# A change to a kernel

A Trainium2 kernel in raw Bass. Each change is traced through the code before it is run; then its result is given, and at the end why.

## The inputs

From the reference program:

~~~python
D_MODEL = 1024
BATCH = 1
SEQ = 256
DEPTH = 1
CHUNK = 64
Q_BLOCK = 128
HEAD_DIM = 64
D_MIX = D_MODEL
SB_HEADS = 8
SB_WIDTH = SB_HEADS * HEAD_DIM
RW_WIDTH = D_MIX - SB_WIDTH
RW_HEADS = RW_WIDTH // HEAD_DIM
DECAY_LORA = 64
AAA_LORA = 64
GATE_LORA = 128
RW_PROJ = 3 * RW_WIDTH + DECAY_LORA + AAA_LORA + GATE_LORA
PROJ_WIDTH = 3 * SB_WIDTH + RW_PROJ
D_FF = 2816
FFN_HALF = 0.5
RMS_EPS = 1e-6
LNX_EPS = 64e-5
GRID_W = 64
CTX_LEN = 256
EPS = 1e-6
N_HEADS = 8
HEAD_DIM_2 = D_MODEL // 16
QK_W = N_HEADS * 2 * HEAD_DIM_2
V_W = N_HEADS * 2 * HEAD_DIM_2
ATTN_SCALE = HEAD_DIM_2 ** -0.5
ROT_FREQS = HEAD_DIM_2 // 4
ROPE_BASE = 10000.0
LAMBDA_STD = 0.1
F_GROUPS = 4
F_GROUP_DIM = D_MODEL // 8
F_W = F_GROUPS * F_GROUP_DIM
Q_OFF = 0
K_OFF = Q_OFF + QK_W
V_OFF = K_OFF + QK_W
F_OFF = V_OFF + V_W
GA_OFF = F_OFF + F_W
GF_OFF = GA_OFF + D_MODEL
PROJ_W = GF_OFF + D_MODEL
N_GROUPS = 4
EXPERTS_PER_GROUP = 4
N_EXPERTS = N_GROUPS * EXPERTS_PER_GROUP
def setup_inputs(seed=0):
    out = dict(first_inputs(seed))
    for name, value in second_inputs(seed + 1).items():
        if name != "x":
            out[name + "_2"] = value
    return out
def setup_inputs(seed=0):
    import zlib
    import numpy as np
    out = dict(_drawn_inputs(seed))
    spreads = {}
    factors = {'sb_q_norm': 3.624,
     'sb_k_norm': 3.914,
     'rw_w2': 5.597,
     'rw_a0': 3.681,
     'rw_k_k': 4.615,
     'rw_k_a': 3.308,
     'rw_ln_w': 3.91,
     'rw_ln_b': 8.0,
     'norm_ffn2': 3.319,
     'b_mod_2': 3.524,
     'norm1_g_2': 8.0,
     'norm2_g_2': 6.545,
     'lam_q1_2': 64.0,
     'lam_k1_2': 64.0,
     'lam_q2_2': 5.192,
     'lam_k2_2': 4.702,
     'subln_g_2': 8.0,
     'b_router_group_2': 8.0,
     'b_router_expert_2': 8.0,
     'final_g_2': 8.106}
    for name, (base, spread) in spreads.items():
        noise = np.random.default_rng([zlib.crc32(name.encode()), seed]).standard_normal(out[name].shape)
        drawn = base * np.exp(spread * noise) if base else spread * noise
        out[name] = __import__('jax').numpy.asarray(drawn.astype(out[name].dtype))
    for name, factor in factors.items():
        out[name] = (out[name] * factor).astype(out[name].dtype)
    return out
~~~

## The kernel

This version passes the check below. Parts that the changes do not touch are left out, as marked.

~~~python
from contextlib import ExitStack
import numpy as np
import concourse.bass as bass
from concourse import mybir
P = 128
F32 = mybir.dt.float32
F32R = mybir.dt.float32r
U32 = mybir.dt.uint32
ACT = mybir.ActivationFunctionType
ALU = mybir.AluOpType
AX_X = mybir.AxisListType.X
T = 256
TT = T // P
D = 1024
KT = D // P
D_FF = 2816
FFC = D_FF // 256
# ... lines 18 to 109 left out
def build(nc, a, out):
    ctx = ExitStack()
    with ctx:
        shared = {
            "act_mix": [("tanh_w", 1), ("sig_g", 1), ("sig_w", 4), ("sig_a", 4), ("decays", 3), ("w_end", 1),
# ... lines 115 to 121 stand in the diff
                       ("gram_b", 4), ("gram_k", 4)],
            "pe_rms": [("sbo_ms", 2), ("y_mean", 2), ("y_var", 2)],
            "pe_tail": [("dft_1", 4), ("dft_2", 2), ("heads_ss", 4), ("logits", 1), ("places", 1), ("moe_sum", 1),
                        ("final_gain", 1)],
                        "dve_mix": [("cum", 2), ("kk_raw", 4), ("bonus_prod", 1), ("kk_unit", 1), ("b_bar", 1), ("k_bar", 1),
# ... lines 127 to 133 stand in the diff
                                  ("root", 2, ("n1", "n2", "n3", "ctx", "n4", "n5", "n6")),
                                  ("scaled", 2, ("n1", "n2", "n3", "ctx", "n4", "n5")),
                                  ("turned", 4, ("n1", "n2", "n3", "ctx", "n4", "n5")),
                                  ("cols_a", 4, ("n2", "ctx", "n4", "n5")),
                                  ("cols_v", 4, ("n2", "ctx", "n4", "n5")),
                                  ("hi", 8, ("n1", "n3")), ("lo", 8, ("n1", "n3")),
# ... lines 140 to 146 left out
        for group, events in shared.items():
            count = 0
            for name, n in events:
                base[name] = (group, count)
                count += n
        def S(name):
            group = base.get(name, (name, 0))[0]
            if group not in sems:
                sems[group] = ctx.enter_context(nc.semaphore(group))
            return sems[group]
        def W(name, n):
            before = base.get(name, (name, 0))[1]
            return S(name), n + before if before else n
        def sb(name, shape):
            return ctx.enter_context(nc.sbuf_tensor(name, shape, F32))
# ... lines 162 to 169 left out
        hall, hall_r = with_r("hall", [P, 2, KT, T])
        gb = sb("gb", [P, 2, D])
# ... lines 172 to 174 left out
        ps = ctx.enter_context(nc.psum_tensor("ps", [P, 8, 512], F32))
# ... lines 176 to 181 left out
        def A(blk, n=1024, off=0):
            return arena[:, blk * 1024 + off:blk * 1024 + off + n]
        def AR(blk, n=1024, off=0):
            return arena_r[:, blk * 1024 + off:blk * 1024 + off + n]
# ... lines 186 to 188 left out
        def slot(n):
            return ring[:, (n % RING) * SLOT:(n % RING + 1) * SLOT]
        def cols(n):
            return slot(n).rearrange("p (k n) -> p k n", k=KT)
# ... lines 193 to 199 stand in the diff
        def n_split(n):
            return n if n < N_WIN else n - (N_FFN2 - N_WIN)
        def hi_cols(n):
            return hi(n).rearrange("p (k n) -> p k n", k=KT)
        def lo_cols(n):
            return lo(n).rearrange("p (k n) -> p k n", k=KT)
        def hi_rows(n):
            return hi(n).rearrange("p (k n) -> p k n", k=2)
        def lo_rows(n):
            return lo(n).rearrange("p (k n) -> p k n", k=2)
# ... lines 210 to 212 left out
        norm_after = {"n2": ("x1_done", 4), "n3": ("x2_done", 4), "n4": ("x3_done", 4), "n5": ("x4_done", 4)}
        N_FFN1 = 0
        N_WIN = N_FFN1 + 3 * FFC
        N_WOUT = N_WIN + 13
        N_FFN2 = N_WOUT + 4
        N_WIN2 = N_FFN2 + 3 * FFC
        N_GATES = N_WIN2 + 14
        N_FO = N_WIN2 + 22
        N_AO = N_FO + 2
        N_O2 = N_AO + 4
        N_EXP = N_O2 + 4
# ... lines 224 to 235 left out
        wmod, wmod_2 = ([A(j, 2048).rearrange("p (k n) -> p k n", k=KT) for j in js] for js in ((0, 2), (4, 6)))
        mod_acc, mod_acc_2, ctx_acc = A(4, 4096), A(8, 2048), A(10, 2048)
        mod_prod = [A(2, 2048).rearrange("p (k n) -> p k n", k=KT)] * 2
        sg = A(19).rearrange("p (b n) -> p b n", b=2)
        hid, hid_lo, hid_hi = (m.rearrange("p (b f n) -> p b f n", b=2, f=2) for m in (A(20), AR(20), AR(12)))
# ... lines 241 to 261 left out
        mix = [tiles(26), tiles(2)]
# ... lines 263 to 274 left out
        both_hi, both_lo = AR(23, 4096).rearrange("p (c k n) -> p c k n", c=2, k=KT), hall_r
# ... lines 276 to 278 left out
        f_t, four_t = tiles(14), tiles(14)
        ga, gf = (A(j, 2048).rearrange("p (k n) -> p k n", k=8) for j in (15, 17))
        rope_raw, rope_sh = ([A(j + g, 512).rearrange("p (f n) -> p f n", f=2) for g in range(2)] for j in (19, 21))
        probs = [A(19 + j).rearrange("p (i n) -> p i n", i=2) for j in range(4)]
        att = [A(23 + j).rearrange("p (t n) -> p t n", t=TT) for j in range(2)]
        att_t = [tiles(j) for j in range(2)]
        heads = A(25, 2048).rearrange("p (h n) -> p h n", h=8)
# ... lines 286 to 295 stand in the diff
        pick, pick_g = (A(3, 256, j).rearrange("p (t n) -> p t n", t=TT) for j in (0, 256))
        pick_t = A(3, 256, 512).rearrange("p (t n) -> p t n", t=TT)
        pos_tab, gate_tab = A(4, 132), A(4, 132, 132)
        n_rounds = A(4, 1, 264)
# ... lines 300 to 302 left out
        def banks(b0):
            return ps[:, b0:b0 + 2, :].rearrange("p b (f n) -> p (b f) n", f=2)
# ... lines 305 to 313 left out
        def _(sp):
            def load(n, src, it=None, per=0):
                if n >= RING:
                    sp.wait_ge(*W("w_used", at(n - RING + 1, it, per)))
                view = slot(n).rearrange("p (k n) -> p k n", k=src.shape[1])
# ... lines 319 to 323 left out
            def ffn(n0, tag):
                def chunk(i, it=None):
                    load(n0 + n_gate(i), c256(tag + "_gate", at(i, it, 2)), it, 6)
                    load(n0 + n_up(i), c256(tag + "_up", at(i, it, 2)), it, 6)
                    if i >= 1:
                        load(n0 + n_down(i - 1), r256(tag + "_down", at(i - 1, it, 2)), it, 6)
# ... lines 330 to 336 left out
                load(n0 + n_down(FFC - 1), r256(tag + "_down", FFC - 1))
# ... lines 338 to 342 left out
            for c in range(4):
                load(N_WOUT + c, r256("w_out", c))
            ffn(N_FFN2, "ffn2")
            W2_ORDER = (4, 5, 6, 7, 0, 1, 2, 3) + tuple(range(8, 22))
            for j, c in enumerate(W2_ORDER):
                load(N_WIN2 + j, c256("w_in_2", c))
            for c in range(2):
                load(N_FO + c, w_four[:, :, c * 512:(c + 1) * 512])
            for c in range(4):
                load(N_AO + c, c256("w_attn_out_2", c))
            for c in range(4):
                load(N_O2 + c, r256("w_out_2", c))
# ... lines 355 to 373 left out
        def _(pool):
# ... lines 375 to 404 left out
            pool.wait_ge(*W("w_used", N_FFN1 + 3 * FFC))
# ... lines 406 to 425 left out
            pool.wait_ge(*W("w_used", N_FFN2))
            modulate("2", wmod_2, 4, 0, [(mod_prod, ctx_acc), (wmod_2, mod_acc_2)])
            pool.wait_ge(*W("x4_done", 4))
# ... lines 429 to 432 left out
        def _(pe):
            def weight(n, it=None, per=0):
                pe.wait_ge(*W(f"w_in_slot{n % RING}", at(16 * (n // RING + 1), it, 16 * per // RING)))
            def split_weight(n, it=None, per=0):
                pe.wait_ge(*W("w_lo", at(n_split(n) + 1, it, per)))
            def mm(out_, lhsT, rhs, start=True, stop=True, group=False):
                return pe.matmul(out_, lhsT, rhs, start=start, stop=stop, skip_group_check=group)
            def norm_transposes(tag, b0=0, src=None):
                for t in range(TT):
                    pe.wait_ge(*W(tag + "_scaled", t + 1))
                    for k in range(KT):
                        m = pe.transpose(ps[:, b0 + k // 2, (k % 2) * T + t * P:(k % 2) * T + (t + 1) * P],
                                         (xn if src is None else src)[:, t, k * P:(k + 1) * P], ident)
                        if t == TT - 1 and k % 2:
                            m.then_inc(S(tag + "_turned"), 1)
# ... lines 448 to 450 left out
            def mm3(out_, w, h, start=True, stop=True, group=False):
                for i, j in ((0, 0), (1, 0), (0, 1)):
                    m = pe.matmul(out_, w[i], h[j], start=start and i + j == 0, stop=stop and j == 1,
                                  skip_group_check=group)
                return m
            def ffn(n0, tag):
                def half(n, bank, it, first=False):
                    split_weight(n, it, 6)
                    for f in range(2):
                        for k in range(KT):
                            if first and f == 0:
                                pe.wait_ge(*W(tag_of_norm[tag] + "_lo", k + 1))
                            m = mm3(ps[:, bank, f * T:(f + 1) * T],
                                    [w[:, k, f * P:(f + 1) * P] for w in (hi_cols(n), lo_cols(n))],
                                    [h_hi[:, k, :], h_lo[:, k, :]], start=k == 0, stop=k == KT - 1)
                    m.then_inc(S("w_used"), 1)
                def down(i, it=None):
                    n = n0 + n_down(i)
                    split_weight(n, it, 6)
                    pe.wait_ge(*W(tag + "_hidden", at(i + 1, it, 2)))
                    for f in range(2):
                        for t in range(TT):
                            for h in range(2):
                                m = mm3(ps[:, 4 + 2 * t + h, :],
                                        [z[:, i % 2, f, t * P:(t + 1) * P] for z in (hid_hi, hid_lo)],
                                        [w[:, f, h * 512:(h + 1) * 512] for w in (hi_rows(n), lo_rows(n))],
                                        start=i == 0 and f == 0, stop=i == FFC - 1 and f == 1, group=True)
                    m.then_inc(S("w_used"), 1)
                def chunk(i, it=None):
                    if i >= 2:
                        pe.wait_ge(*W(tag + "_silu", at(i - 1, it, 2)))
                    half(n0 + n_gate(i), 2 * (i % 2), it, i == 0)
                    if i >= 2:
                        pe.wait_ge(*W(tag + "_hidden", at(i - 1, it, 2)))
                    half(n0 + n_up(i), 2 * (i % 2) + 1, it)
# ... lines 486 to 494 left out
                if n0 == N_FFN2:
                    pe.wait_ge(*W("mod_kept_2", 16))
                    pe.wait_ge(*W("f2_hidden", FFC))
# ... lines 498 to 504 stand in the diff
                        for t in range(TT):
                            for h in range(2):
                                m = mm(ps[:, 4 + 2 * t + h, :], lhs(2 * c + f)[:, t * P:(t + 1) * P],
                                       rows(n0 + c)[:, f, h * 512:(h + 1) * 512],
                                       start=c == 0 and f == 0, stop=c == 3 and f == 1, group=True)
                    m.then_inc(S("w_used"), 1)
# ... lines 511 to 515 left out
            norm_transposes("n1", 4)
# ... lines 517 to 533 left out
            norm_transposes("n2")
            normed("n2")
            h_t = hall[:, 1]
            def project(j, token_major=False):
                n = N_WIN + j
                weight(n)
                if j >= 4:
                    pe.wait_ge(*W("win_copied", j - 3))
                for f in range(2):
                    for k in range(KT):
                        if token_major:
                            m = mm(ps[:, j % 4, f * 256:(f + 1) * 256], h_t[:, k, f * P:(f + 1) * P],
                                   cols(n)[:, k, :], start=k == 0, stop=k == KT - 1)
                        else:
                            m = mm(ps[:, j % 4, f * T:(f + 1) * T], cols(n)[:, k, f * P:(f + 1) * P], h_t[:, k, :],
                                   start=k == 0, stop=k == KT - 1)
                m.then_inc(S("w_used"), 1)
            lora_w, lora_a, lora_g = small_w["w2"], small_w["a2"], small_w["g2"]
            def four(b0, f, sem):
                for k in range(4):
                    m = f(ps[:, b0 + k // 2, (k % 2) * T:(k % 2 + 1) * T], k)
                    if k % 2:
                        m.then_inc(S(sem), 1)
# ... lines 557 to 579 left out
            def by_token(src, b0, sem):
                for t in range(TT):
                    for k in range(4):
                        m = pe.transpose(ps[:, b0 + t, k * P:(k + 1) * P], src[:, k, t * P:(t + 1) * P], ident)
                    m.then_inc(S(sem), 1)
# ... lines 585 to 603 left out
            def gram(src, t, b0, sem):
                for h in range(8):
# ... lines 606 to 609 left out
                    if h % 4 == 3:
                        m.then_inc(S(sem), 1)
# ... lines 612 to 661 left out
            def inv(level, t, what):
                for h in range(8):
# ... lines 664 to 666 left out
                    for q in range(2):
                        half = slice(q * CH, (q + 1) * CH)
# ... lines 669 to 690 left out
            for c in range(NCH):
                t, base = c // 2, (c % 2) * CH
                rows_ = slice(base, base + CH)
# ... lines 694 to 726 left out
            pe.wait_ge(*W("y_kept", 4))
            four(4, lambda o, k: mm(o, head_mean, y_rw[:, k, :]), "y_mean")
            pe.wait_ge(*W("y_sq", 2))
# ... lines 730 to 736 stand in the diff
            pe.wait_ge(*W("mod_cols", 3))
            pe.wait_ge(*W("f2_hidden", FFC))
            norm_transposes("ctx", 0, ctx_x)
            def product(j, group, part=slice(0, 2)):
                n = N_WIN2 + j
                split_weight(n)
                if j >= 2:
                    pe.wait_ge(*W("w2_copied", j - 1))
                b0 = 2 * (j % 2)
                if group == "v":
                    for t in range(4):
                        for k in range(KT):
                            m = mm3(ps[:, b0 + t // 2, (t % 2) * 256:(t % 2 + 1) * 256],
                                    [z[:, t // 2, k, (t % 2) * P:(t % 2 + 1) * P] for z in (both_hi, both_lo)],
                                    [hi_cols(n)[:, k, :], lo_cols(n)[:, k, :]], start=k == 0, stop=k == KT - 1)
                else:
                    for f in range(2):
                        for k in range(KT):
                            if group == "k":
                                o = ps[:, b0 + f, part.start * T:part.stop * T]
                                h = [z[:, part, k, :] for z in (both_hi, both_lo)]
                            else:
                                o = ps[:, b0, f * T:(f + 1) * T]
                                h = [z[:, 1, k, :] for z in (both_hi, both_lo)]
                            m = mm3(o, [w[:, k, f * P:(f + 1) * P] for w in (hi_cols(n), lo_cols(n))], h,
                                    start=k == 0, stop=k == KT - 1)
                if part.stop == 2:
                    m.then_inc(S("w_used"), 1)
            pe.wait_ge(*W("ctx_lo", 1))
            for j in range(2):
                product(j, "k", slice(0, 1))
            norm_transposes("n4", 4)
            pe.wait_ge(*W("n4_lo", 1))
            for j in range(2):
                product(j, "k", slice(1, 2))
# ... lines 772 to 784 left out
            pe.wait_ge(*W("lam_prod", 1))
            mm(ps[:, 1, 0:2], ones, small[:, 34:36]).then_inc(S("lam_sum"), 1)
            def weights_by_key(h):
                for t in range(TT):
# ... lines 789 to 793 left out
                    m.then_inc(S("att_turned"), 1)
# ... lines 795 to 818 left out
            pe.wait_ge(*W("dft_mid", 4))
            dft_n = C("dft_n").rearrange("p (t c n) -> p t c n", t=TT, c=2)
            for g in range(4):
                for t in range(TT):
                    for c in range(2):
                        m = mm(ps[:, 2 + g // 2, (g % 2) * T:(g % 2 + 1) * T], dft_mid[:, t, g, c * P:(c + 1) * P],
                               dft_n[:, t, c, :], start=t == 0 and c == 0, stop=t == 1 and c == 1)
                if g % 2:
                    m.then_inc(S("dft_2"), 1)
            pe.wait_ge(*W("heads_sq", 2))
            for h in range(8):
# ... lines 830 to 855 stand in the diff
            for t in range(TT):
                for k in range(KT):
                    mm(ps[:, 0, 32 * t:32 * t + 20], hall[:, 1, k, t * P:(t + 1) * P], w_route[:, k, :],
                       start=k == 0, stop=False)
                m = mm(ps[:, 0, 32 * t:32 * t + 20], ones[0:1, :], row_f[:, 1024:1044], start=False)
# ... lines 861 to 870 left out
            pe.wait_ge(*W("x4_done", 4))
            for b in range(4):
                m = mm(ps[:, 4 + b, :], zero_blk, cst[:, 0:512], stop=False, group=True)
            m.then_inc(S("gathered"), 1)
            def scatter(i):
# ... lines 876 to 878 left out
                for t in range(TT):
                    for h in range(2):
                        m = mm(ps[:, 4 + 2 * t + h, :], pick_t[:, t, :], y_e[:, h * 512:(h + 1) * 512], start=False,
                               stop=False, group=True)
# ... lines 883 to 885 left out
            with pe.Fori(0, n_r * (E // 2)) as i:
                pe.wait_ge(*W("picked", i + 1))
                for k in range(KT):
# ... lines 889 to 896 left out
                for e in range(2):
                    for w in range(2):
                        for c in range(2):
                            n = N_EXP + 4 * e + 2 * w + c
                            weight(n, i, 12)
                            for k in range(KT):
                                m = mm(ps[e * SLOTS:(e + 1) * SLOTS, w, c * 256:(c + 1) * 256],
                                       h_sel[:, k, e * SLOTS:(e + 1) * SLOTS], cols(n)[:, k, :], start=k == 0,
                                       stop=k == KT - 1)
                            m.then_inc(S("w_used"), 1)
# ... lines 907 to 916 left out
                for e in range(2):
                    for c in range(2):
                        n = N_EXP + 8 + 2 * e + c
                        weight(n, i, 12)
                        for f in range(2):
                            for h in range(2):
                                m = mm(ps[e * SLOTS:(e + 1) * SLOTS, 2 + h, :],
                                       hs_t[:, 2 * c + f, e * SLOTS:(e + 1) * SLOTS],
                                       rows(n)[:, f, h * 512:(h + 1) * 512], start=c == 0 and f == 0,
                                       stop=c == 1 and f == 1, group=True)
                        m.then_inc(S("w_used"), 1)
            scatter(n_r * (E // 2)).then_inc(S("moe_sum"), 1)
            for h in range(2):
                m = mm(ps[:, h, :], ones[0:1, :], row_f[:, h * 512:(h + 1) * 512])
            m.then_inc(S("final_gain"), 1)
        @block.scalar
        def _(act):
            def f(out_, in_, func, **kw):
                return act.activation(out_, in_, func, **kw)
# ... lines 936 to 945 left out
            def norm_cols(tag, gain, shift=None, b0=0, c=1):
                for k in range(4, 8):
                    act.wait_ge(*W(tag + "_turned", k // 2 + 1))
                    f(hall[:, c, k, :], ps[:, b0 + k // 2, (k % 2) * T:(k % 2 + 1) * T], ACT.Identity,
                      scale=gain(k), bias=shift(k) if shift else 0.0).then_inc(S(tag + "_cols_a"), 1)
# ... lines 951 to 955 left out
            def split(n, it=None, per=0):
                act.wait_ge(*W(f"w_in_slot{n % RING}", at(16 * (n // RING + 1), it, 16 * per // RING)))
                if n >= HI_RING:
                    act.wait_ge(*W("w_used", at(n - HI_RING + 1, it, per)))
                f(hi(n), slot(n), ACT.Copy).then_inc(S("w_hi"), 1)
# ... lines 961 to 976 left out
            def ffn(n0, tag):
                def chunk(i, it=None):
                    act.wait_ge(*W("w_used", at(n0 + n_gate(i) + 1, it, 6)))
# ... lines 980 to 992 left out
            for g in range(2):
                for h in range(2):
                    bank = 1 + h if g == 0 else (3 if h == 0 else 0)
                    act.wait_ge(*W("gates_summed", 2 * g + h + 1))
                    f(gb[:, g, h * 512:(h + 1) * 512], ps[:, bank, :], ACT.Copy).then_inc(S("gates_kept"), 1)
# ... lines 998 to 1002 left out
            def copy_out(j):
                act.wait_ge(*W("w_used", N_WIN + j + 1))
# ... lines 1005 to 1015 left out
                f(o, bank, ACT.Copy).then_inc(S("win_copied"), 1)
# ... lines 1017 to 1036 left out
            f(w_end, w_in_.rearrange("p k (c n) -> p k c n", n=CH)[:, :, :, CH - 1], ACT.Copy).then_inc(
# ... lines 1038 to 1041 left out
            for h in range(2):
                act.wait_ge(*W("lora_g", h + 1))
                f(g_rw[:, 2 * h:2 * h + 2, :], ps[:, 4 + h, :].rearrange("p (f n) -> p f n", f=2),
                  ACT.Copy).then_inc(S("g_copied"), 1)
# ... lines 1046 to 1057 left out
            for t in range(TT):
                act.wait_ge(*W("b_turned", t + 1))
                f(b_tok[:, t, :], ps[:, 4 + t, :], ACT.Copy).then_inc(S("b_tok"), 1)
# ... lines 1061 to 1067 left out
            for t in range(TT):
                act.wait_ge(*W("k_turned", t + 1))
                f(k_tok[:, t, :], ps[:, 6 + t, :], ACT.Copy).then_inc(S("k_tok"), 1)
# ... lines 1071 to 1102 left out
            for level in range(6):
                for t in range(TT):
# ... lines 1105 to 1109 left out
                    f(inv_x[:, 8 * t:8 * t + 8, :], ps[:, t, :].rearrange("p (i n) -> p i n", n=CH),
                      ACT.Copy).then_inc(S("x_kept"), 1)
            for c in range(NCH):
# ... lines 1113 to 1115 left out
                f(rhs_z[rows_, c % 2, :], ps[rows_, 0, :], ACT.Copy).then_inc(S("rhs_kept"), 1)
                act.wait_ge(*W("rec_y", c + 1))
                f(y_rw[:, :, c * CH:(c + 1) * CH], ps[:, 2 + c % 2, 0:256].rearrange("p (k n) -> p k n", k=4),
                  ACT.Copy).then_inc(S("y_kept"), 1)
# ... lines 1120 to 1126 left out
            for n in range(HI_RING):
                split(N_FFN2 + n)
# ... lines 1129 to 1137 left out
            def mod(j, k):
                return modc[:, 8 * j + k:8 * j + k + 1]
            def high(c, tag):
                act.wait_ge(*W(tag + "_cols_v", 4))
                act.wait_ge(*W(tag + "_cols_a", 4))
                f(both_hi[:, c], hall[:, c], ACT.Copy).then_inc(S(tag + "_high"), 1)
            split(N_WIN2)
            act.wait_ge(*W("mod_cols", 3))
            norm_cols("ctx", lambda k: mod(5, k), lambda k: mod(4, k), 0, 0)
            high(0, "ctx")
            split(N_WIN2 + 1)
            norm("n4")
            split(N_WIN2 + 2)
            norm_cols("n4", lambda k: mod(1, k), lambda k: mod(0, k), 4)
            high(1, "n4")
            halves = lambda b: ps[:, b, :].rearrange("p (f n) -> p f n", f=2)
            for j in range(22):
                act.wait_ge(*W("w_used", N_WIN2 + j + 1))
                b0 = 2 * (j % 2)
                if j < 4:
                    f(k_all[:, 2 * j:2 * j + 2, 0:T], ps[:, b0:b0 + 2, 0:T], ACT.Copy)
                if j < 8:
                    if j >= 2:
                        act.wait_ge(*W("roped", j - 1))
                    f(rope_raw[j % 2], ps[:, b0:b0 + 2, T:2 * T] if j < 4 else halves(b0),
                      ACT.Copy).then_inc(S("w2_copied"), 1)
                elif j < 12:
                    f(v_all[:, :, (j - 8) * 256:(j - 7) * 256], banks(b0), ACT.Copy).then_inc(S("w2_copied"), 1)
                else:
                    o = f_t if j < 14 else ga if j < 18 else gf
                    first = 2 * ((j - 12) % 2 if j < 14 else (j - 14) % 4)
                    f(o[:, first:first + 2, :], halves(b0), ACT.Copy).then_inc(S("w2_copied"), 1)
                if j + HI_RING < 22:
                    if j + HI_RING == 14:
                        act.wait_ge(*W("roped", 8))
                    split(N_WIN2 + j + HI_RING)
# ... lines 1174 to 1183 left out
            def keep_head(h):
                act.wait_ge(*W("att_o", h + 1))
                f(heads[:, h, :], ps[:, 1, 0:T], ACT.Copy).then_inc(S("heads_kept"), 1)
# ... lines 1187 to 1189 left out
            for h in range(8):
                if h + 1 < 8:
                    attend(h + 1)
                for t in range(TT):
                    act.wait_ge(*W("att_turned", 2 * h + t + 1))
                    if h >= 2 and t == 0:
                        act.wait_ge(*W("att_o", h - 1))
                    f(att_t[h % 2][:, :, t * P:(t + 1) * P], ps[:, 2 + t, :].rearrange("p (k n) -> p k n", k=4),
                      ACT.Copy).then_inc(S("att_t"), 1)
                if h:
                    keep_head(h - 1)
            keep_head(7)
            act.dma_start(w_route[:, :, 0:4], a["w_router_group_2"].rearrange("(k p) n -> p k n", p=P)).then_inc(
                S("route_in"), 16)
# ... lines 1204 to 1209 stand in the diff
                    f(dft_mid[:, t, 2 * g:2 * g + 2, :], halves(4 + 2 * t + g), ACT.Copy).then_inc(S("dft_mid"), 1)
            act.wait_ge(*W("heads_kept", 8))
            for j in range(2):
                f(heads_sq[:, 4 * j:4 * j + 4, :], heads[:, 4 * j:4 * j + 4, :], ACT.Square).then_inc(
                    S("heads_sq"), 1)
            for g in range(2):
                act.wait_ge(*W("dft_2", g + 1))
# ... lines 1217 to 1229 stand in the diff
            f(rt(7, 8), rt(6, 8), ACT.Exp).then_inc(S("route_exp"), 1)
            act.wait_ge(*W("route_diff", 1))
            f(rt(9, 2), rt(8, 2), ACT.Exp).then_inc(S("route_exp"), 1)
            act.wait_ge(*W("y_kept_v", 1))
            act.sem_inc(S("y_kept_a"), 1)
            act.wait_ge(*W("rounds", 1))
            n_r = act.value_load(n_rounds[0:1, 0:1].bitcast(U32), min_val=1, max_val=4)
            with act.Fori(0, n_r * (E // 2)) as i:
                act.wait_ge(*W("gathered", i * 2 + 3))
                for k in range(4, 8):
                    f(h_sel[:, k, :], ps[:, 1, (k - 4) * P:(k - 3) * P], ACT.Identity, scale=mod(3, k),
                      bias=mod(2, k)).then_inc(S("h_sel_a"), 1)
                for e in range(2):
                    half = slice(e * SLOTS, (e + 1) * SLOTS)
                    act.wait_ge(*W("w_used", i * 12 + (N_EXP + 4 * e + 2)))
                    f(hs[half, :], ps[half, 0, :], ACT.Silu).then_inc(S("hs_silu"), 1)
                act.wait_ge(*W("hs_turned", i + 1))
                f(hs_t, ps[:, 2, :].rearrange("p (k n) -> p k n", k=4), ACT.Copy).then_inc(S("hs_t"), 1)
                act.wait_ge(*W("w_used", i * 12 + (N_EXP + 12)))
                f(y_e[:, 0:512], ps[:, 2, :], ACT.Copy).then_inc(S("y_kept_a"), 1)
            act.wait_ge(*W("x5_done", 4))
            for t in range(TT):
                f(gated[:, t, :], x[:, t, :], ACT.Square, accum_out=ssum[:, t:t + 1]).then_inc(S("n6_ss"), 1)
# ... lines 1253 to 1256 left out
        def _(v):
            steps = [0]
            def link(ins):
                steps[0] += 1
                ins.then_inc(S("v_step"), 1)
                v.wait_ge(*W("v_step", steps[0]))
# ... lines 1263 to 1269 left out
            def split(n, it=None, per=0):
                v.wait_ge(*W("w_hi", at(n_split(n) + 1, it, per)))
                tt(lo(n), slot(n), hi(n), ALU.subtract).then_inc(S("w_lo"), 1)
            def norm_cols_lo(tag, gain):
                for k in range(KT):
                    v.wait_ge(*W(tag + "_hi", (k // 2 + 1) * 2))
                    stt(h_lo[:, k, :], ps[:, 4 + k // 2, (k % 2) * T:(k % 2 + 1) * T], gain(k), h_hi[:, k, :],
                        ALU.mult, ALU.subtract).then_inc(S(tag + "_lo"), 1)
            def norm_cols(tag, gain, shift=None, b0=0, c=1):
                for k in range(4):
                    v.wait_ge(*W(tag + "_turned", k // 2 + 1))
                    src = ps[:, b0 + k // 2, (k % 2) * T:(k % 2 + 1) * T]
                    o = hall[:, c, k, :]
                    if shift:
                        m = ts(o, src, gain(k), shift(k), ALU.mult, ALU.add)
                    else:
                        m = ts(o, src, gain(k), None, ALU.mult)
                    m.then_inc(S(tag + "_cols_v"), 1)
            def add_rows(tag, used, scale):
                v.wait_ge(*W("w_used", used))
                for t in range(TT):
                    for h in range(2):
                        s = slice(h * 512, (h + 1) * 512)
                        stt(x[:, t, s], ps[:, 4 + 2 * t + h, :], scale, x[:, t, s], ALU.mult, ALU.add).then_inc(
                            S(tag), 1)
            def products(tag, j, it=None):
                v.wait_ge(*W(f"wmod_in{j % 2}_{tag}", at(16 * (j // 2 + 1), it, 16 * MOD_PER_IT[tag] // 2)))
                w = (wmod if tag == "1" else wmod_2)[j % 2]
                if tag == "2":
                    if j:
                        v.wait_ge(*W("mod_kept_2", at(2 * j - 1, it, 2 * MOD_PER_IT[tag])))
                    for k in range(KT):
# ... lines 1302 to 1305 left out
                for k in range(KT):
# ... lines 1307 to 1310 left out
            def ffn(n0, tag):
                def chunk(i, it=None):
# ... lines 1313 to 1315 left out
                    v.wait_ge(*W("w_used", at(n0 + n_up(i) + 1, it, 6)))
                    v.wait_ge(*W(tag + "_silu", at(i + 1, it, 2)))
                    if i >= 2:
                        v.wait_ge(*W("w_used", at(n0 + n_down(i - 2) + 1, it, 6)))
# ... lines 1320 to 1326 left out
                    tt(h_low, h, h_high, ALU.subtract).then_inc(S(tag + "_hidden"), 1)
# ... lines 1328 to 1380 left out
            tt(sig_w, cum, sig_w, ALU.subtract).then_inc(S("cum"), 1)
# ... lines 1382 to 1431 left out
            for sem, ab, rb, b0 in (("gram_b", ab_t, rb_t, 0), ("gram_k", ak_t, rk_t, 4)):
                for j in range(4):
                    v.wait_ge(*W(sem, j + 1))
                    src = ps[:, b0 + j, :].rearrange("p (i w n) -> p i w n", w=2, n=CH)
                    for w, o, mask in ((0, ab, "strict"), (1, rb, "incl")):
                        tt(o[:, 4 * j:4 * j + 4, :], src[:, :, w, :],
                           C(mask).unsqueeze(1).broadcast_to([P, 4, CH]), ALU.mult).then_inc(S(sem + "_masked"), 1)
# ... lines 1439 to 1487 left out
            for j in range(2):
                v.wait_ge(*W("y_mean", j + 1))
                tt(y_c[:, 2 * j:2 * j + 2, :], y_rw[:, 2 * j:2 * j + 2, :],
                   ps[:, 4 + j, :].rearrange("p (f n) -> p f n", f=2), ALU.subtract).then_inc(S("y_centred"), 1)
# ... lines 1492 to 1498 left out
            tt(mix[1], y_n, g_rw, ALU.mult).then_inc(S("rw_out"), 1)
# ... lines 1500 to 1512 left out
            split(N_WIN2)
            add_rows("x3_done", N_FFN2 + 3 * FFC, 0.5)
            def mod(j, k):
                return modc[:, 8 * j + k:8 * j + k + 1]
            l0 = VEC_AT["lam_q1_2"][0]
            tt(small[:, 34:36], vec[:, l0:l0 + 2], vec[:, l0 + 2:l0 + 4], ALU.mult).then_inc(S("lam_prod"), 1)
            ts(small[:, 44:45], V("subln_g_2"), 1.0 - LAM_INIT, None, ALU.mult).then_inc(S("head_gain"), 1)
            v.wait_ge(*W("mod_cols", 3))
            def low(c, tag):
                v.wait_ge(*W(tag + "_high", 1))
                tt(both_lo[:, c], hall[:, c], both_hi[:, c], ALU.subtract).then_inc(S(tag + "_lo"), 1)
            norm_cols("ctx", lambda k: mod(5, k), lambda k: mod(4, k), 0, 0)
            low(0, "ctx")
            split(N_WIN2 + 1)
            norm_rows("n4")
            split(N_WIN2 + 2)
            norm_cols("n4", lambda k: mod(1, k), lambda k: mod(0, k), 4)
# ... lines 1530 to 1532 left out
            for j in range(8):
                if j:
                    split(N_WIN2 + j + 2)
# ... lines 1536 to 1554 left out
            for j in range(10, 22):
                split(N_WIN2 + j)
# ... lines 1557 to 1562 left out
            def combine(n):
# ... lines 1564 to 1568 left out
                if n >= 4:
                    v.wait_ge(*W("att_turned", n - 3))
# ... lines 1571 to 1576 left out
            v.wait_ge(*W("lam_exp", 1))
            link(tt(small[:, 45:46], small[:, 33:34], small[:, 32:33], ALU.subtract))
            link(ts(small[:, 45:46], small[:, 45:46], -LAM_INIT, None, ALU.add))
            for n in range(16):
# ... lines 1581 to 1586 stand in the diff
                v.wait_ge(*W("heads_root", 2 * j + 2))
                hr = heads_rms[:, 4 * j:4 * j + 4, :]
# ... lines 1589 to 1604 stand in the diff
                else:
                    v.wait_ge(*W("w_used", used))
                for t in range(TT):
                    for h in range(2):
                        s = slice(h * 512, (h + 1) * 512)
                        link(tt(gated[:, t, s], ps[:, 4 + 2 * t + h, :], gb[:, gate, s], ALU.mult))
                        tt(x[:, t, s], x[:, t, s], gated[:, t, s], ALU.add).then_inc(S(tag), 1)
            add_gated("x4_done", 0, N_O2 + 4)
            norm_rows("n5")
            norm_cols("n5", lambda k: mod(3, k), lambda k: mod(2, k))
            r16 = lambda j: rt(j).rearrange("p (t e) -> p t e", t=TT)
            r4 = lambda j: rt(j, 8).rearrange("p (t e) -> p t e", t=TT)
            r1 = lambda j: rt(j, 2)
            b16 = lambda m: m.unsqueeze(2).broadcast_to([P, TT, 16])
            b4 = lambda m: m.unsqueeze(2).broadcast_to([P, TT, 4])
            rev16 = C("rev").unsqueeze(1).broadcast_to([P, TT, 16])
            rev4 = C("rev")[:, 0:4].unsqueeze(1).broadcast_to([P, TT, 4])
# ... lines 1622 to 1632 left out
            tt(r4(6), r4(0), b4(r1(2)), ALU.subtract).then_inc(S("route_max"), 1)
# ... lines 1634 to 1637 left out
            link(ts(rt(11, 8), rt(3, 8), 1.0, BIG, ALU.subtract, ALU.mult))
# ... lines 1639 to 1644 left out
            tt(r1(8), r1(15), r1(12), ALU.subtract).then_inc(S("route_diff"), 1)
# ... lines 1646 to 1658 left out
            link(ts(rt(21), rt(4), 1.0, 1e6, ALU.subtract, ALU.mult))
# ... lines 1660 to 1675 left out
            def build_picks(i):
                for t in range(TT):
                    for e in range(2):
                        p_ = pos_tab[:, bass.ds(i * 4 + (2 * e + t), 1)]
                        g_ = gate_tab[:, bass.ds(i * 4 + (2 * e + t), 1)]
                        s = slice(e * SLOTS, (e + 1) * SLOTS)
# ... lines 1682 to 1689 left out
            with v.Fori(0, n_r * (E // 2)) as i:
                v.wait_ge(*W("gathered", i * 2 + 2))
                for k in range(4):
                    ts(h_sel[:, k, :], ps[:, 0, k * P:(k + 1) * P], mod(3, k), mod(2, k), ALU.mult,
                       ALU.add).then_inc(S("h_sel_v"), 1)
                for e in range(2):
                    half = slice(e * SLOTS, (e + 1) * SLOTS)
                    v.wait_ge(*W("w_used", i * 12 + (N_EXP + 4 * e + 4)))
                    v.wait_ge(*W("hs_silu", i * 2 + (e + 1)))
                    tt(hs[half, :], hs[half, :], ps[half, 1, :], ALU.mult).then_inc(S("hs"), 1)
                v.wait_ge(*W("pick_turned", i + 1))
                v.tensor_copy(pick_t, ps[:, 3, 0:T].rearrange("p (t n) -> p t n", t=TT)).then_inc(S("pick_t"), 1)
                build_picks(i + 1)
                v.wait_ge(*W("w_used", i * 12 + (N_EXP + 12)))
                v.tensor_copy(y_e[:, 512:1024], ps[:, 3, :]).then_inc(S("y_kept_v"), 1)
            add_gated("x5_done", 1, sem="moe_sum")
            v.wait_ge(*W("final_gain", 1))
            for t in range(TT):
                v.wait_ge(*W("n6_root", t + 1))
                link(v.reciprocal(rstd[:, t:t + 1], rstd[:, t:t + 1]))
                stt(xn[:, t, :].rearrange("p (b n) -> p b n", b=2), x[:, t, :].rearrange("p (b n) -> p b n", b=2),
                    rstd[:, t:t + 1], ps[:, 0:2, :], ALU.mult, ALU.mult).then_inc(S("final"), 1)
def kernel(**inputs):
# ... lines 1713 to 1725 left out
~~~

## The check

Each version is built for the chip and then run in the instruction-level simulator with its race detector on. The run must end, and the outputs must be finite and agree with the reference within bounds. A version can fail by a data race, a semaphore race, a deadlock, NaN or inf, wrong values, a read of memory that it has not written, or a refusal by the build. The simulator fills memory that was never written with NaN and refuses most reads of bytes that still belong to an earlier tile.

## Change 1, to the kernel above

~~~diff
--- before.py
+++ after.py
@@ -115,7 +115,7 @@
                         ("kk_sq", 1), ("g_copied", 2), ("kk_norm", 1), ("q_sq", 1), ("b_tok", 2), ("k_sq", 1),
                         ("q_root", 1), ("k_tok", 2), ("k_root", 1)],
             "act_rms": [("sbo_sq", 2), ("sbo_root", 1), ("y_sq", 2), ("y_root", 1)],
-            "act_tail": [("dft_mid", 4), ("heads_sq", 2), ("four_t", 2), ("heads_root", 4), ("gates_sig", 2),
+            "act_tail": [("dft_mid", 4), ("heads_sq", 2), ("heads_root", 4), ("gates_sig", 2), ("heads_hi", 2), ("y_mix_hi", 4),
                          ("route_exp", 2)],
             "pe_mix": [("lora_w", 2), ("lora_a", 2), ("lora_g", 2), ("kk_ms", 2), ("bonus_sum", 2),
                        ("v_turned", 2), ("b_turned", 2), ("k_turned", 2), ("q_ms", 2), ("k_ms", 2),
@@ -127,7 +127,7 @@
                         ("arz", 4), ("bonus_v", 1), ("v_tok", 4), ("qz", 2), ("kn", 1), ("gram_b_masked", 8),
                         ("gram_k_masked", 8)],
             "dve_out": [("sb_out", 4), ("y_centred", 2), ("rw_out", 1)],
-            "dve_tail": [("lam_prod", 1), ("head_gain", 1), ("heads_normed", 2), ("y_four", 2), ("y_mix", 4),
+            "dve_tail": [("lam_prod", 1), ("head_gain", 1), ("y_four", 2), ("y_mix", 4),
                          ("route_max", 1), ("route_diff", 1), ("chosen", 1), ("tables", 10), ("rounds", 1)],
         }
         for what, count, tags in (("ss", 2, ("n1", "n2", "n3", "ctx", "n4", "n5", "n6")),
@@ -193,7 +193,8 @@
         def rows(n):
             return slot(n).rearrange("p (k n) -> p k n", k=2)
         def hi(n):
-            blocks = (15, 13, 17) if n < N_WIN2 else (15, 0, 17) if n < N_GATES else (19, 0, 21)
+            blocks = (15, 13, 17) if n < N_WIN2 else (15, 0, 17) if n < N_GATES else (
+                (19, 0, 21) if n < N_FO else (11, 21, 6))
             return AR(blocks[n % HI_RING], SLOT)
         def lo(n):
             return ring_r[:, (n % RING) * SLOT:(n % RING + 1) * SLOT]
@@ -286,10 +287,13 @@
         heads_sq = A(23, 2048).rearrange("p (h n) -> p h n", h=8)
         heads_rms = A(19, 2048).rearrange("p (h n) -> p h n", h=8)
         dft_mid = A(2, 2048).rearrange("p (t g n) -> p t g n", t=TT, g=4)
+        four_hi, four_lo = (AR(j).rearrange("p (k n) -> p k n", k=4) for j in (13, 14))
+        heads_hi, heads_lo, y_mix_hi, y_mix_lo = (AR(j, 2048).rearrange("p (k n) -> p k n", k=8)
+                                                  for j in (23, 25, 2, 4))
         y_mix = A(4, 2048).rearrange("p (k n) -> p k n", k=8)
         gated = A(6, 2048).rearrange("p (t n) -> p t n", t=TT)
         SLOTS = 64
-        w_route, row_f = A(9, 160).rearrange("p (k n) -> p k n", k=KT), A(10, 1044)[0:1, :]
+        w_route, row_f = A(9, 160).rearrange("p (k n) -> p k n", k=KT), A(9, 1044, 160)[0:1, :]
         h_sel = A(0).rearrange("p (k n) -> p k n", k=KT)
         hs, hs_t = A(1, 512), A(1, 512, 512).rearrange("p (k n) -> p k n", k=4)
         y_e = A(2)
@@ -498,7 +502,7 @@
                     mod_columns(0, mod_acc_2)
                     mod_columns(32, ctx_acc).then_inc(S("mod_sums"), 1)
                 down(FFC - 1)
-            def out_rows(n0, lhs, tag):
+            def out_rows(n0, lhs):
                 for c in range(4):
                     weight(n0 + c)
                     for f in range(2):
@@ -730,7 +734,7 @@
             four(6, lambda o, k: mm(o, head_mean, sq[:, k, :]), "y_var")
             pe.wait_ge(*W("rw_out", 1))
             pe.wait_ge(*W("y_centred", 2))
-            out_rows(N_WOUT, lambda k: mix[k // 4][:, k % 4, :], "wout")
+            out_rows(N_WOUT, lambda k: mix[k // 4][:, k % 4, :])
             norm_transposes("n3", 4)
             ffn(N_FFN2, "f2")
             pe.wait_ge(*W("ctx_scaled", 2))
@@ -830,26 +834,40 @@
                 m = mm(ps[:, 4 + h // 2, (h % 2) * T:(h % 2 + 1) * T], ones, heads_sq[:, h, :])
                 if h % 2:
                     m.then_inc(S("heads_ss"), 1)
-            pe.wait_ge(*W("four_t", 2))
+            pe.wait_ge(*W("four_lo", 2))
             pe.wait_ge(*W("heads_kept", 8))
             for c in range(2):
-                weight(N_FO + c)
-                w = slot(N_FO + c).rearrange("p (k n) -> p k n", k=4)
+                split_weight(N_FO + c)
+                w = [z.rearrange("p (k n) -> p k n", k=4) for z in (hi(N_FO + c), lo(N_FO + c))]
                 for m_ in range(4):
                     for k in range(4):
-                        m = mm(ps[:, 2 * c + m_ // 2, (m_ % 2) * T:(m_ % 2 + 1) * T], w[:, k, m_ * P:(m_ + 1) * P],
-                               four_t[:, k, :], start=k == 0, stop=k == 3)
+                        m = mm3(ps[:, 2 * c + m_ // 2, (m_ % 2) * T:(m_ % 2 + 1) * T],
+                                [z[:, k, m_ * P:(m_ + 1) * P] for z in w], [four_hi[:, k, :], four_lo[:, k, :]],
+                                start=k == 0, stop=k == 3)
                 m.then_inc(S("w_used"), 1)
-            pe.wait_ge(*W("heads_normed", 2))
             for c in range(4):
-                weight(N_AO + c)
+                n = N_AO + c
+                split_weight(n)
                 for f in range(2):
                     for k in range(KT):
-                        m = mm(ps[:, 4 + c, f * T:(f + 1) * T], cols(N_AO + c)[:, k, f * P:(f + 1) * P],
-                               heads[:, k, :], start=k == 0, stop=k == KT - 1)
+                        if c == 0 and f == 0:
+                            pe.wait_ge(*W("heads_lo", k // 4 + 1))
+                        m = mm3(ps[:, 4 + c, f * T:(f + 1) * T],
+                                [w[:, k, f * P:(f + 1) * P] for w in (hi_cols(n), lo_cols(n))],
+                                [heads_hi[:, k, :], heads_lo[:, k, :]], start=k == 0, stop=k == KT - 1)
                 m.then_inc(S("w_used"), 1)
-            pe.wait_ge(*W("y_mix", 4))
-            out_rows(N_O2, lambda k: y_mix[:, k, :], "o2")
+            for c in range(4):
+                n = N_O2 + c
+                split_weight(n)
+                pe.wait_ge(*W("y_mix_lo", c + 1))
+                for f in range(2):
+                    for t in range(TT):
+                        for h in range(2):
+                            m = mm3(ps[:, 4 + 2 * t + h, :],
+                                    [y[:, 2 * c + f, t * P:(t + 1) * P] for y in (y_mix_hi, y_mix_lo)],
+                                    [w[:, f, h * 512:(h + 1) * 512] for w in (hi_rows(n), lo_rows(n))],
+                                    start=c == 0 and f == 0, stop=c == 3 and f == 1, group=True)
+                m.then_inc(S("w_used"), 1)
             norm_transposes("n5")
             normed("n5")
             pe.wait_ge(*W("route_in", 48))
@@ -1204,6 +1222,8 @@
             act.dma_start(w_route[:, :, 4:20], a["w_router_expert_2"].rearrange("(k p) n -> p k n", p=P)).then_inc(
                 S("route_in"), 16)
             act.dma_start(row_f, a["rows"][:, 0:1044]).then_inc(S("route_in"), 16)
+            split(N_FO)
+            act.wait_ge(*W("att_turned", 16))
             for t in range(TT):
                 for g in range(2):
                     act.wait_ge(*W("dft_1", 2 * t + g + 1))
@@ -1217,13 +1237,28 @@
                 if g == 0:
                     act.wait_ge(*W("dft_mid", 4))
                 f(four_t[:, 2 * g:2 * g + 2, :], halves(2 + g), ACT.Copy).then_inc(S("four_t"), 1)
+                act.wait_ge(*W("four_t", g + 1))
+                f(four_hi[:, 2 * g:2 * g + 2, :], four_t[:, 2 * g:2 * g + 2, :], ACT.Copy).then_inc(S("four_hi"), 1)
             act.wait_ge(*W("att_a", 16))
+            split(N_FO + 1)
             for j in range(4):
                 act.wait_ge(*W("heads_ss", j + 1))
                 f(heads_rms[:, 2 * j:2 * j + 2, :], halves(4 + j), ACT.Sqrt, scale=1.0 / P,
                   bias=EPS_COL).then_inc(S("heads_root"), 1)
             for m in (gf, ga):
                 f(m, m, ACT.Sigmoid).then_inc(S("gates_sig"), 1)
+            for n in range(N_AO, N_O2):
+                split(n)
+                if n == N_AO:
+                    for j in range(2):
+                        s4 = slice(4 * j, 4 * j + 4)
+                        act.wait_ge(*W("heads_normed", j + 1))
+                        f(heads_hi[:, s4, :], heads[:, s4, :], ACT.Copy).then_inc(S("heads_hi"), 1)
+            for c in range(4):
+                s2 = slice(2 * c, 2 * c + 2)
+                split(N_O2 + c)
+                act.wait_ge(*W("y_mix", c + 1))
+                f(y_mix_hi[:, s2, :], y_mix[:, s2, :], ACT.Copy).then_inc(S("y_mix_hi"), 1)
             norm("n5")
             norm_cols("n5", lambda k: mod(3, k), lambda k: mod(2, k))
             act.wait_ge(*W("route_max", 1))
@@ -1581,6 +1616,12 @@
                 combine(n)
                 if n + 2 < 16:
                     row_max(n + 2)
+            split(N_FO)
+            for g in range(2):
+                v.wait_ge(*W("four_hi", g + 1))
+                tt(four_lo[:, 2 * g:2 * g + 2, :], four_t[:, 2 * g:2 * g + 2, :], four_hi[:, 2 * g:2 * g + 2, :],
+                   ALU.subtract).then_inc(S("four_lo"), 1)
+            split(N_FO + 1)
             v.wait_ge(*W("heads_kept", 8))
             v.wait_ge(*W("head_gain", 1))
             for j in range(2):
@@ -1589,16 +1630,29 @@
                 link(v.reciprocal(hr, hr))
                 ho = heads[:, 4 * j:4 * j + 4, :]
                 stt(ho, ho, small[:, 44:45], hr, ALU.mult, ALU.mult).then_inc(S("heads_normed"), 1)
+                if j:
+                    split(N_AO)
+                v.wait_ge(*W("heads_hi", j + 1))
+                tt(heads_lo[:, 4 * j:4 * j + 4, :], ho, heads_hi[:, 4 * j:4 * j + 4, :], ALU.subtract).then_inc(
+                    S("heads_lo"), 1)
             v.wait_ge(*W("gates_sig", 2))
             for c in range(2):
                 v.wait_ge(*W("w_used", N_FO + c + 1))
                 tt(y_mix[:, 4 * c:4 * c + 4, :], gf[:, 4 * c:4 * c + 4, :], banks(2 * c), ALU.mult).then_inc(
                     S("y_four"), 1)
+            split(N_AO + 1)
+            split(N_AO + 2)
             for c in range(4):
                 s2 = slice(2 * c, 2 * c + 2)
+                if c == 0:
+                    split(N_AO + 3)
                 v.wait_ge(*W("w_used", N_AO + c + 1))
                 link(tt(ga[:, s2, :], ga[:, s2, :], ps[:, 4 + c, :].rearrange("p (f n) -> p f n", f=2), ALU.mult))
                 tt(y_mix[:, s2, :], y_mix[:, s2, :], ga[:, s2, :], ALU.add).then_inc(S("y_mix"), 1)
+                split(N_O2 + c)
+                v.wait_ge(*W("y_mix_hi", c + 1))
+                tt(y_mix_lo[:, s2, :], y_mix[:, s2, :], y_mix_hi[:, s2, :], ALU.subtract).then_inc(
+                    S("y_mix_lo"), 1)
             def add_gated(tag, gate, used=None, sem=None):
                 if sem:
                     v.wait_ge(*W(sem, 1))
~~~

### Trace

1. The diff in order.
   - Group `act_tail` drops `four_t` and gains `heads_hi` (2) and `y_mix_hi` (4). `dve_tail` drops `heads_normed`.
   - `hi()` takes blocks (11, 21, 6) from N_FO on.
   - New views: `four_hi` in block 13, `four_lo` 14, `heads_hi` 23-24, `heads_lo` 25-26, `y_mix_hi` 2-3, `y_mix_lo` 4-5. `row_f` moves to block 9 at offset 160.
   - `out_rows` loses its tag argument.
   - TensorE: the N_FO, N_AO and N_O2 products become `mm3` with split weights. The `y_mix` wait of 4 becomes `y_mix_lo` c+1 inside the loop.
   - ScalarE: splits of N_FO through N_O2+3, plus the three high-part copies.
   - VectorE: the matching weight splits and the low parts.

2. Chunk numbers: FFC = 11, so N_WIN = 33, N_WOUT = 46, N_FFN2 = 50, N_WIN2 = 83, N_GATES = 97, N_FO = 105, N_AO = 107, N_O2 = 111, N_EXP = 115. `n_split(105)` = 105-17 = 88. The earlier splits cover 0..32 and 50..104, which is 88 splits, so waiting `w_lo` at 89 is exact. ScalarE issues 105, 106, 107..110, 111..114. VectorE issues 105, 106, 107 (at j = 1), 108, 109, 110 (at c = 0), then 111..114. Both are in order, so every `w_hi` and `w_lo` count names its own chunk.

3. Do the grouped semaphores still count in issue order? ScalarE increments `dft_mid`, `heads_sq`, `heads_root`, `gates_sig`, `heads_hi`, `y_mix_hi`, `route_exp`, as listed. `four_t` is interleaved with others but now has a semaphore of its own. `heads_normed` is also its own, and `y_four` then `y_mix` remain ordered in `dve_tail`. Bases and order agree.

4. Do the high-part blocks collide? Mod 3, chunk 105 goes to 11-12, 106 to 21-22, 107 to 6-7, 108 to 11-12, 109 to 21-22, 110 to 6-7, 111 to 11-12, 112 to 21-22, 113 to 6-7, 114 to 11-12.
   - Reuse waits `w_used` at n-2, meaning the product of n-3 is done.
   - Chunk 106 covers `probs[2]` and `probs[3]`, and ScalarE first waits `att_a` 16.
   - `row_f` ends at block 10 offset 180, clear of block 11. Its former place would have reached block 11.
   - `gated` (6-7) is written only after `w_used` N_O2+4 = 115.
   - The definitions of the attention operands are left out, so blocks 6, 11 and 13 are not settled further. ScalarE's writes there come after `keep_head(7)`, which waits `att_o` 8.

5. Are the low parts in place legally? `four_lo` overlays `four_t`, `heads_lo` overlays `heads` and `y_mix_lo` overlays `y_mix`, each element onto itself. Each subtract waits for the matching high copy, `four_hi` g+1, `heads_hi` j+1 or `y_mix_hi` c+1, so ScalarE has finished reading. `heads_hi` replaces `heads_sq`, whose readers finished with `heads_ss`: the roots precede `heads_normed`, and ScalarE's copy waits for that. `y_mix_hi` overlays `dft_mid`, last read for `dft_2`. These close.

6. Is there a cycle among the waits?
   - `four_lo` needs `four_hi`, which needs `dft_2`, issued by TensorE before its `four_lo` wait.
   - Split 107 needs `w_used` 105, already met. `heads_hi` then needs `heads_normed` 1, and VectorE reaches that after `heads_root` 2.
   - Split 108 needs `w_used` 106, 109 needs 107 and 110 needs 108, the first AO chunk, which uses only 107.
   - VectorE performs 108, 109 and 110 before it waits for AO results, so all four AO chunks can run.
   - Split 111 needs `w_used` 109, 112 needs 110, 113 needs 111 and 114 needs 112. The last is the first O2 chunk, which needs `w_lo` for 111 and `y_mix_lo` 1, both supplied in VectorE's c = 0 trip.

   No circular wait appears in the printed lines.

7. The PSUM banks at the AO to O2 change. AO chunk c writes `ps[:, 4 + c, ...]`: banks 4, 5, 6, 7 for c = 0..3. VectorE reads them one per trip with `ga[:, s2, :], ps[:, 4 + c, :]`. The O2 product writes `ps[:, 4 + 2 * t + h, :]`, which for t, h in 0..1 is banks 4, 5, 6 and 7, already in its first chunk with `start=c == 0 and f == 0`. What keeps the O2 writes behind VectorE's reads? Previously it was `pe.wait_ge(*W("y_mix", 4))`, which covered all four reads. That line is gone.

8. Running the first trip:
   - VectorE at c = 0 waits `w_used` 108, reads bank 4, increments `y_mix` to 1, splits 111, waits `y_mix_hi` 1 and increments `y_mix_lo` to 1.
   - TensorE, having issued all four AO chunks, waits `w_lo` for chunk 111 and `y_mix_lo` 1. Both are now met.
   - It writes bank 4 (t = 0, h = 0), whose read is finished. Next comes bank 5 (t = 0, h = 1), then 6 and 7.
   - VectorE at c = 1 waits only `w_used` 109 and reads bank 5. Its trips c = 2 and 3 read banks 6 and 7.

   Nothing makes TensorE wait for those reads.

9. Could another wait order them indirectly? Between `y_mix_lo` 1 and the bank 5 write, TensorE has no wait. `split_weight(111)` depends on ScalarE's split 111, which needs `w_used` 109, a TensorE count. ScalarE's copy at c = 1 needs `y_mix` 2, but TensorE consults that chain only through `y_mix_lo` 2, after chunk 0 has written all four banks. In fact the first O2 chunk's completion gates split 114, and VectorE's c = 2 and c = 3 reads do not precede it by any wait. The suspicion follows through to a failure.

10. Consequences: the O2 write to bank 5 and VectorE's read of AO output in bank 5 share all partitions with no order. The Trainium skill's PSUM page says two engines on one bank and quadrant at once raise a collision. The late reads in banks 6 and 7 may also take O2 partial sums in place of attention output. Those wrong values are a consequence of the same missing order.

11. Remaining place: N_FO writes banks 0-3 after `four_lo` 2, which follows ScalarE's copies of banks 2 and 3; banks 0 and 1 were freed by `heads_kept` 8. AO chunks write banks 4-7 after `heads_lo` 2, which follows all four `heads_root` reads for j = 1. The wait at k = 0 is only `heads_lo` 1, and chunk 0 writes bank 4, released by `heads_root` 2; chunk 1 comes after `heads_lo` 2. These close.

12. Forecast: splits, counts and in-place low parts hold. The unordered write of banks 5-7 by the first O2 chunk against VectorE's reads exists on every schedule, as no wait joins them, and the race detector meets it before any output comparison. A data race is expected.

Verdict before the run: it fails with a data race (chance of passing: 4 in 100).

### Result

The version failed with a data race.

~~~text
PsumBankConflict: PSUM bank conflict (core 0): PE WRITE(ps) and the earlier DVE READ(ps) both use PSUM bank 5, partitions 0-31, and nothing orders them: the earlier instruction is DVE instruction #771 and engine PE is only synchronized with DVE instructions through #770.
Prior Instruction I-8419 : DVE TensorTensor wait:S[w_used]>=109 out=[dt.float32@arena_set+15872:[[27648, 128], [1, 512]]] in=[dt.float32@arena_set+15872:[[27648, 128], [1, 512]], dt.float32@ps_set+2560:[[4096, 128], [1, 512]]] op=AluOpType.mult  update:S[v_step]++1
Current Instruction I-5971 :  PE Matmult out=[dt.float32@ps_set+2560:[[4096, 128], [1, 512]]] in=[dt.float32r@arena_r_51_set+11776:[[27648, 128], [1, 512]], dt.float32r@arena_r_51_set+2048:[[27648, 128], [1, 128]]] start_tensor_calc=True stop_tensor_calc=False tile_size=(128, 128) tile_position=(0, 0) 
~~~

## Trying a fix

Steps 7 to 9 found this: DVE instruction #771, waiting `w_used` 109, reads bank 5 at c = 1; PE, synchronized only through #770, writes bank 5 for chunk 111. Restoring the dropped `y_mix` 4 wait before the N_O2 loop orders all four bank reads.

~~~diff
--- before.py
+++ after.py
@@ -857,4 +857,5 @@
                                 [heads_hi[:, k, :], heads_lo[:, k, :]], start=k == 0, stop=k == KT - 1)
                 m.then_inc(S("w_used"), 1)
+            pe.wait_ge(*W("y_mix", 4))
             for c in range(4):
                 n = N_O2 + c
~~~

The fourth `y_mix` increment follows every read of banks 4-7, so chunk 111 cannot meet them. No cycle arises: splits 111 to 113 need `w_used` at most 111, reached by the attention products, and VectorE increments `y_mix` to 4 before split 114, which needs the first N_O2 product. The `y_mix` base in `dve_tail` is unchanged. The remaining risk is a hidden collision of the new blocks 6, 11 or 13 with left-out operands, or of later reuse. Chance of passing: 85 in 100.

The patched version passed the check.

The pass confirms that the restored `y_mix` 4 wait cures the race, and no fault over blocks 6, 11 or 13 showed; the patched version was not run on a chip. The split products stay. The wait gives up overlap: `y_mix` 4 follows `y_mix_lo` 3, so chunks 111 to 113 no longer start between VectorE's trips, and only chunk 114's `split_weight` and `y_mix_lo` 4 can still hold TensorE back. A wait per bank would order less, though chunk 111 would still need `y_mix` 4 before its first write to bank 7.

## Why change 1 failed

The deciding rule is in the Trainium skill's PSUM page: a TensorE write and a VectorE read on one bank and quadrant at once raise `PSUM_COLLISION`, so the two must be ordered where they share a bank and a quadrant. Before the change the single `y_mix` 4 wait did this, besides saying that the operands were ready. A chip is exposed to the collision and to overwritten AO sums (not run).

The trace in hindsight. The forecast of a data race was right, and steps 7 to 9 decided it. Step 4 left blocks 6, 11 and 13 open on omitted attention operands, and step 11's release of banks 0 and 1 rests partly on left-out lines. The patched version keeps those blocks and banks and passes, so neither doubt was a fault that the check could see. Step 10's partial sums in banks 6 and 7 are possible, but the run stopped at the conflict before it could show them.

To carry over. When one wait for all of a consumer's reads becomes a per-chunk wait, check for every chunk that the earlier reads of each PSUM bank and quadrant it writes are ordered before the write, by that count or by another wait, not just that its operands are ready.
